# A change to a kernel

A Trainium2 kernel in raw Bass. Each change is traced through the code before it is run; then its result is given, and at the end why.

## The inputs

From the reference program:

~~~python
D_MODEL = 1024
BATCH = 1
SEQ = 512
DEPTH = 1
GRID_W = 64
CTX_LEN = 256
N_MIXERS = 4
EPS = 1e-6
N_MOD = 6
FNET_GROUPS = 4
FNET_GROUP_DIM = D_MODEL // FNET_GROUPS
NA_HEADS = 16
NA_HEAD_DIM = D_MODEL // NA_HEADS
NA_WIN_ROWS = 8
NA_WIN_COLS = 16
SG_CHUNK = 128
SG_GROUPS = 4
SG_DIM = D_MODEL
SG_GROUP_DIM = SG_DIM // SG_GROUPS
ATT_HEADS = 16
ATT_KV_HEADS = 4
ATT_GROUP = ATT_HEADS // ATT_KV_HEADS
ATT_HEAD_DIM = D_MODEL // ATT_HEADS
ATT_Q_BLOCK = 128
ROPE_THETA = 10000.0
FFN_DIM = 2816
FFN_CONV = 3
MIX_WIDTH = D_MODEL
RWKV_WIDTH = MIX_WIDTH // 2
POOL_WIDTH = MIX_WIDTH - RWKV_WIDTH
HEAD_SIZE = 64
N_HEADS = RWKV_WIDTH // HEAD_SIZE
D_DECAY_LORA = max(32, int(round(1.8 * RWKV_WIDTH ** 0.5 / 32)) * 32)
D_AAA_LORA = max(32, int(round(1.8 * RWKV_WIDTH ** 0.5 / 32)) * 32)
D_GATE_LORA = max(32, int(round(0.6 * RWKV_WIDTH ** 0.8 / 32)) * 32)
POOL_WINDOWS = (2, 4, 8, 16)
N_POOL_GROUPS = len(POOL_WINDOWS)
RWKV_COLS = sum(SPLIT_SIZES[:6])
def setup_inputs(seed=0):
    out = dict(first_inputs(seed))
    for name, value in second_inputs(seed + 1).items():
        if name != "x":
            out[name + "_2"] = value
    return out
def setup_inputs(seed=0):
    import zlib
    import numpy as np
    out = dict(_drawn_inputs(seed))
    spreads = {}
    factors = {'b_mod': 4.217,
     'g_norm_mix': 8.0,
     'g_norm_ffn': 7.515,
     'b_ffn_conv': 38.191,
     'w_lora_up_2': 7.835,
     'a0_2': 4.908,
     'ln_b_2': 8.0,
     'k_k_2': 3.08}
    for name, (base, spread) in spreads.items():
        noise = np.random.default_rng([zlib.crc32(name.encode()), seed]).standard_normal(out[name].shape)
        drawn = base * np.exp(spread * noise) if base else spread * noise
        out[name] = jnp.asarray(drawn.astype(out[name].dtype))
    for name, factor in factors.items():
        out[name] = (out[name] * factor).astype(out[name].dtype)
    return out
~~~

## The kernel

This version passes the check below. Parts that the changes do not touch are left out, as marked.

~~~python
from contextlib import ExitStack
import numpy as np
import concourse.bass as bass
from concourse import mybir
P = 128
T = 512
D = 1024
KT = D // P
F = 2816
FT = F // P
TT_ = T // P
FG = 256
# ... lines 13 to 30 left out
NSYS = 2 * NCP
IN_ORDER = [("wa", 0), ("gx", 0), ("k", 0), ("k", 1), ("k", 2), ("k", 3), ("v", 0), ("v", 1), ("r", 0), ("r", 1), ("pool", 0), ("r", 2),
            ("r", 3), ("v", 2), ("v", 3), ("pool", 1), ("pool", 2), ("pool", 3)]
IN_FIRST = {"wa": 1536, "gx": 1600, "k": 512, "r": 0, "v": 1024, "pool": 1696}
IN_STARTS = [IN_FIRST[name] + P * p for name, p in IN_ORDER]
IN_SHIFTED = [unit for unit in IN_ORDER if unit[0] != "pool"]
NRW = len(IN_SHIFTED)
IN_STARTS_RW = [IN_FIRST[name] + P * p for name, p in IN_SHIFTED]
U_DFT = 0
U_FNET = 1
U_UP0 = U_FNET + KT
U_DN0 = U_UP0 + 2 * FT
U_UP1 = U_DN0 + FT
U_DN1 = U_UP1 + 2 * FT
U_IN = U_DN1 + FT
U_OUT = U_IN + len(IN_STARTS)
U_UP2 = U_OUT + KT
U_DN2 = U_UP2 + 2 * FT
NU = U_DN2 + FT
RING = 4
AHEAD = 3
LOW_PARTS = 4
# ... lines 53 to 58 stand in the diff
F_POOL = 4
X0_POOL = 4
VEC = {}
NVEC = 0
for _name, _n in (("c", KT), ("b_mod", 6 * KT), ("g_mix", KT), ("g_ffn", KT), ("conv", 3 * FT), ("b_conv", FT),
                  ("g_ffn1", KT), ("g_in", KT), ("mu", len(IN_STARTS_RW)), ("w0", PAIRS), ("a0", PAIRS),
                  ("k_k", PAIRS), ("k_a", PAIRS), ("r_k", PAIRS), ("ln_w", PAIRS), ("ln_b", PAIRS),
                  ("pool_scale", len(WINDOWS)), ("g_ffn2", KT), ("g_mid", KT), ("g_last", KT), ("eps", 1), ("gn_eps", 1)):
    VEC[_name] = NVEC
    NVEC += _n
NCONST = 3 * P + len(WINDOWS) * PADW
NMASK = 2 * P
def seq_bank(m):
    return m % 7
ACC_BANK = 4
DC_BANK = 3
def high_turn(t):
    return t + 1 + (t > 1) + (t > 2)
def chan_bank(t):
    return (t + 1) % 7
def fnet_bank(m):
    return (2, 3, 6, 0, 1)[m % 5]
# ... lines 81 to 84 left out
STATS = ("f0", "mid", "f1", "x2", "f2")
# ... lines 86 to 88 left out
    last, turns, res = {}, {}, []
# ... lines 90 to 99 left out
        last[n] = i
# ... lines 101 to 103 left out
        self.bank, self.AA, self.MBR, self.MK, self.G1, self.BT, self.KT, self.VT = bank, AA, MBR, MK, G1, BT, KT, VT
        self.GH, self.MT, self.TT, self.X, self.S, self.RP = GH, MT, TT, X, S, RP
# ... lines 106 to 142 left out
def build(nc, a_vec, a_const, a_mask, a_x, a_xt, a_cs, a_wmod, a_w, a_lora, a_pool, out):
# ... lines 144 to 146 left out
    MUL, ADD, SUB, MAX = ALU.mult, ALU.add, ALU.subtract, ALU.max
    with ExitStack() as ctx:
# ... lines 149 to 163 left out
        xT = view("xT", [P, KT, T], o_x)
# ... lines 165 to 181 left out
        ident, ones, bones = const[:, 0:P], const[:, P:2 * P], const[:, 2 * P:3 * P]
# ... lines 183 to 186 left out
        def v(name, i=0, n=1):
            return vec[:, VEC[name] + i:VEC[name] + i + n]
# ... lines 189 to 227 left out
        o_tb = o_misc + 4 * 4 * T
        def tiles(name, first, n=1):
            return view(name, [P, n, T], o_hid + 4 * T * first)
        rAR = view("rAR", [P, 2, PAIRS, T], o_hid)
        rA, rR = rAR[:, 0, :, :], rAR[:, 1, :, :]
        rB, rK = tiles("rB", 8, 4), tiles("rK", 12, 4)
        rV, rBonus, rG = tiles("rV", 16, 4), tiles("rBonus", 20, 4), tiles("rG", 24, 4)
        pooled = tiles("pooled", 28, 4)
        pk = [tiles(f"pk{p}", n)[:, 0, :] for p, n in enumerate((32, 33, 30, 31))]
        sq = [t[:, 0, :] for t in (tiles("sq0", 34), tiles("sq1", 35), tiles("sq2", 18), tiles("sq3", 19))]
        rt, rkt = tiles("rt", 36, 2), tiles("rkt", 38, 2)
        wa, gx, scan_mask = tiles("wa", 39), tiles("gx", 40), tiles("scan_mask", 41)
        pads = view("pads", [P, 2, T + 4], o_misc + 4 * (T + PADW))
        lora = view("lora", [P, 2, RW], o_acc)
        g_lora = view("g_lora", [P, RW], o_tb)
        w_pool = view("w_pool", [P, len(WINDOWS), P], o_tb + 4 * T)
        pool_b = view("pool_b", [P, PADW + T], o_sums + 1280)
        pool_c = view("pool_c", [P, PADW + T], o_misc)
        pchunk = fresh("pchunk", [P, PAIRS, NCH])
        norms = fresh("norms", [P, PAIRS, NSYS])
        one_minus_mu = small[:, 0:NRW]
# ... lines 249 to 254 stand in the diff
        tri_m = view("tri_m", [P, SB, SB], o_hid + 32 * t4)
        tri_x = view("tri_x", [P, SB, SB], o_hid + 34 * t4)
        tri_p = view("tri_p", [P, SB * SB // 4], o_tb)
        off = view("off", [P, PAIRS * NSYS, SB], o_acc)
        cent = sumsq[:, P:2 * P]
        def half_set(n, **places):
            def w(name, shape):
                return view(f"{name}{n}", shape, places[name])
            return Buffers(
                bank=4 * n, AA=w("AA", [P, 4 * NCP, HS]), MBR=w("MBR", [P, 2, NCP, CH]), MK=w("MK", [P, 2, 2, NCP, CH]),
                G1=w("G1", [P, NCP, 2, P]), BT=w("BT", [P, T]), KT=w("KT", [P, T]), VT=w("VT", [P, T]), GH=w("GH", [P, 2, NSYS, HS]),
                MT=w("MT", [P, NCH, P]), TT=w("TT", [P, NSYS, CH]), X=w("X", [P, NSYS, CH]), S=w("S", [P, NCH, HS]), RP=w("RP", [P, T]))
        sets = [half_set(0, AA=o_act, MBR=o_act + 2 * t4, MK=o_act + 3 * t4, G1=o_act + 5 * t4, BT=o_act + 7 * t4, KT=o_act + 8 * t4, VT=o_act + 9 * t4,
                         GH=o_act + 10 * t4, MT=o_act + 12 * t4, RP=o_act + 14 * t4, TT=o_hid + 36 * t4, X=o_hid + 38 * t4, S=o_hid + 40 * t4),
                half_set(1, AA=o_whi + 6 * t4, G1=o_whi + 2 * t4, MBR=o_whi, VT=o_whi + t4, MT=o_whi + 4 * t4, MK=o_wlo, GH=o_wlo + 2 * t4,
                         RP=o_wlo + 4 * t4, BT=o_wlo + 6 * t4, KT=o_wlo + 7 * t4, TT=o_hid + 37 * t4, X=o_hid + 39 * t4, S=o_hid + 41 * t4)]
        masks = sumsq[:, 0:2 * CH].rearrange("p (k t) -> p k t", t=CH)
        def triangle_block(copy, p, e):
            r = slice(e * SB, (e + 1) * SB)
            copy(sets[p % 2].TT[r, :, e % 2 * SB:(e % 2 + 1) * SB].rearrange("q (h c) t -> q h c t", h=2), systems_of(tri_t, p)[r]).then_inc(sem("tri_blocks"), 1)
        def over_chunks(tile, n):
            return tile.unsqueeze(1).unsqueeze(1).to_broadcast([tile.shape[0], 2, n, tile.shape[1]])
        ps = ctx.enter_context(nc.psum_tensor("ps", [P, 8, T], f32))
        sems = {}
        def sem(name):
            if name not in sems:
                sems[name] = ctx.enter_context(nc.semaphore(name))
            return sems[name]
        raw_full = [sem(f"raw_full{i}") for i in range(RING)]
        wm_full = [sem(f"wm_full{i}") for i in range(15)]
        wm_place = wm_places()
        def wm_buf(n):
            tensor, first = [x for x in ((wm_ring, 0), (wm_early, 3), (wm_mid, 7), (wm_mid2, 13), (wm_late, 15)) if x[1] <= n][-1]
            return tensor[:, n - first, :]
        mod_accs = {SH1: (mod_acc, None), SC1: (mod_acc2, None), GT1: (mod_acc, SH1), SH2: (mod_acc3, None), SC2: (mod_acc, GT1), GT2: (mod_acc3, SH2)}
        def acc_of(vv):
            return mod_accs[vv][0][:, :]
        def running_sum(vv):
            return ps[:, ACC_BANK:ACC_BANK + 2, :].rearrange("p b t -> p (b t)") if vv in (GT1, SH2, SC2) else acc_of(vv)
        hi_done, lo_done = sem("hi_done"), sem("lo_done")
        unit_used = sem("unit_used")
        tensor_step, vector_step, scalar_step, pool_step = ([sem(f"{e}_step{i}") for i in range(2)] for e in ("tensor", "vector", "scalar", "pool"))
        v_chain, a_chain = sem("v_chain"), sem("a_chain")
        block = ctx.enter_context(nc.Block())
        def step_waits(eng, p):
            def on(sems_, steps):
                return lambda name: eng.wait_ge(sems_[p % 2], at(steps, p, name))
            return on(tensor_step, PE_STEPS), on(vector_step, VE_STEPS), on(scalar_step, AC_STEPS), lambda name: eng.wait_ge(pool_step[p % 2], pool_at(p, name))
        def ffn_sems(s):
            names = ["down_tile", "x_new", "nx_sq", "nx_sum"]
# ... lines 305 to 310 stand in the diff
            for t in range(TT_):
                sp.dma_start(x_tok[:, t, :], a_x[t * P:(t + 1) * P, :]).then_inc(sem(f"loaded_x{t}"), 16)
                sp.dma_start(cs_raw[:, t, 0:NSIN + 1], a_cs[:, t, 0:NSIN + 1]).then_inc(sem(f"loaded_cs{t}"), 16)
                sp.dma_start(cs_raw[:, t, NSIN + 1:NY], a_cs[:, t, NCOS + 1:NCOS + NSIN]).then_inc(sem(f"loaded_cs{t}"), 16)
            def load_unit(u):
                if u >= RING:
                    sp.wait_ge(lo_done, u - RING + 1)
                sp.dma_start(raw[:, u % RING, :], a_w[u]).then_inc(raw_full[u % RING], 16)
            def load_wm(i):
                n, flag, _, before = wm_place[i]
                if before == BY_COLUMN:
                    sp.wait_ge(sem("mod_mm"), mod_turn(SH1))
                elif before is not None:
                    sp.wait_ge(sem("wm_used"), sums_through(before))
                sp.dma_start(wm_buf(n), a_wmod[MOD_ORDER[i // KT] * KT + i % KT]).then_inc(wm_full[flag], 16)
            for i in range(2 * KT):
                load_wm(i)
                if i == 3:
                    sp.dma_start(const[:, :], a_const).then_inc(sem("loaded_once"), 16)
                if i == 6:
                    load_unit(0)
            for u in range(1, RING):
                load_unit(u)
            u = RING
            for i in range(2 * KT, 5 * KT):
                if i == 2 * KT:
                    sp.wait_ge(sem("seq_mm"), KT)
                load_wm(i)
                if i == 3 * KT - 1:
                    sp.wait_ge(sem("wm_used"), sums_through(2 * KT - 3))
                    sp.dma_start(xT[:, :, :], a_xt).then_inc(sem("loaded_once"), 16)
# ... lines 342 to 345 left out
            def load_through(first, last):
# ... lines 347 to 351 left out
                if turns > 1:
                    with sp.Fori(0, turns) as i:
                        for j in range(RING):
                            sp.wait_ge(lo_done, i * RING + (n + j - RING + 1))
                            sp.dma_start(raw[:, j, :], a_w[bass.ds(i * RING + (n + j), 1)].rearrange("a p n -> p (a n)")).then_inc(raw_full[j], 16)
                    n += turns * RING
                while n < last:
                    load_unit(n)
                    n += 1
            sp.wait_ge(sem("chan_mm"), KT + 1)
            for i in range(5 * KT, 5 * KT + 4):
                load_wm(i)
            load_through(u, U_UP0 + 7)
            for i in range(5 * KT + 4, 6 * KT - 1):
                load_wm(i)
            load_through(U_UP0 + 7, U_UP0 + 11)
            load_wm(6 * KT - 1)
            load_through(U_UP0 + 11, U_UP0 + 20)
            sp.wait_ge(sem("mod_mm"), 6)
            sp.dma_start(lora[:, :, :], a_lora[:, 0:2, :]).then_inc(sem("loaded_lora"), 16)
            sp.dma_start(g_lora[:, :], a_lora[:, 2, :]).then_inc(sem("loaded_lora"), 16)
            sp.dma_start(w_pool[:, :, :], a_pool).then_inc(sem("loaded_lora"), 16)
            load_through(U_UP0 + 20, U_IN + 6)
            sp.wait_ge(sem("stat"), turn_of("f1"))
            for o in range(2):
                q = slice(o * CH, (o + 1) * CH)
# ... lines 378 to 387 stand in the diff
                pool.wait_ge(hi_done, u + 1)
                for q in range(LOW_PARTS):
                    c = slice(q * D // LOW_PARTS, (q + 1) * D // LOW_PARTS)
                    ins = nc.gpsimd.tensor_tensor(w_lo[:, slot, c], raw[:, slot, c], w_hi[:, slot, c].bitcast(f32), SUB)
                    ins.then_inc(lo_done if q == LOW_PARTS - 1 else sem("lo_part"), 1)
            def low_through(first, last):
                n = first
                while n % RING and n < last:
                    low(n, n % RING)
                    n += 1
                turns = (last - n) // RING
                if turns > 1:
                    with pool.Fori(0, turns) as i:
                        for j in range(RING):
                            low(i * RING + (n + j), j)
                    n += turns * RING
                while n < last:
                    low(n, n % RING)
                    n += 1
            def sum_squares(stage, u):
                s, done = ffn_sems(stage), stage * FT
                for m in range(1, KT - stage):
# ... lines 410 to 412 left out
                    if m > 1:
                        pool.wait_ge(s["nx_sum"], m - 1)
                    nc.gpsimd.tensor_tensor(sumsq[:, :], sq_buf[:, 0, :] if m == 1 else sumsq[:, :], sq_buf[:, m, :], ADD).then_inc(s["nx_sum"], 1)
# ... lines 416 to 475 left out
            nc.gpsimd.tensor_tensor(cent, cent, ident, ADD).then_inc(sem("centre"), 1)
# ... lines 477 to 502 left out
            def second_factor(p):
# ... lines 504 to 508 left out
                for e in (0, 2):
                    r = slice(e * SB, (e + 1) * SB)
# ... lines 511 to 528 left out
            for b_ in (pool_b, pool_c):
                n_chain[0] += 1
                nc.gpsimd.memset(b_[:, 0:PADW], 0.0).then_inc(sem("pool_chain"), 1)
                pool.wait_ge(sem("pool_chain"), n_chain[0])
            for g in range(len(WINDOWS)):
                pooling(g, WINDOWS[g])
            second_factor(2)
            second_factor(3)
            gated(0)
            gated(1)
            gated(2)
            out_low("N")
            out_low("RO")
            out_low("RO")
            gated(3)
            out_low("Y")
            low_through(u_next, NU)
            f2 = ffn_sems(2)
            for h in range(2):
                x = slice(h * HALF, (h + 1) * HALF)
                for m in range(1, KT - h):
                    pool.wait_ge(f2["nx_sq"], h * KT + m + 1)
# ... lines 551 to 556 stand in the diff
                act.wait_ge(s, n)
            def high(u, slot, turn, first=False):
                act.wait_ge(raw_full[slot], 16 * (turn + 1))
                if not first:
                    act.wait_ge(unit_used, u - RING + 1)
                nc.scalar.activation(w_hi[:, slot, :], raw[:, slot, :], ACT.Copy).then_inc(hi_done, 1)
            def high_n(u):
                if u < NU:
                    high(u, u % RING, u // RING, u < RING)
            n_chain = [0]
            def chain(ins):
                n_chain[0] += 1
                ins.then_inc(a_chain, 1)
                act.wait_ge(a_chain, n_chain[0])
            after(sem("loaded_vec"), 16)
            nc.scalar.activation(c_silu, v("c", 0, KT), ACT.Silu).then_inc(sem("c_silu"), 1)
            nc.scalar.activation(small[:, 48:49], v("eps"), ACT.Sqrt)
            for t in range(TT_):
                after(sem(f"loaded_x{t}"), 16)
                chain(nc.scalar.activation(junk[:, :], x_tok[:, t, :], ACT.Square, accum_out=x_ss[:, t:t + 1]))
                nc.scalar.activation(x_ss[:, t:t + 1], x_ss[:, t:t + 1], ACT.Sqrt, bias=v("eps"), scale=1.0 / D).then_inc(sem("x_sd"), 1)
                nc.scalar.activation(xn_hi[:, t * D:(t + 1) * D], x_tok[:, t, :], ACT.Copy).then_inc(sem("in_hi"), 1)
                after(sem(f"loaded_cs{t}"), 32)
                after(sem("x_rstd"), t + 1)
                nc.scalar.activation(cs_hi[:, t * NY:(t + 1) * NY], cs_raw[:, t, :], ACT.Copy, scale=x_ss[:, t:t + 1]).then_inc(sem("in_hi"), 1)
            high_n(0)
            after(sem("cs_lo"), TT_)
            def y_out(m):
                after(sem("seq_mm"), m + 1)
                nc.scalar.activation(y_raw[:, m, :], ps[:, seq_bank(m), :], ACT.Copy).then_inc(sem("y_raw"), 1)
            def y_high(m):
                after(sem("y_raw"), m + 1)
                nc.scalar.activation(y_hi[:, m * NY + 1:(m + 1) * NY], y_raw[:, m, 1:NY], ACT.Copy, scale=gain[:, m:m + 1]).then_inc(sem("y_hi"), 1)
            def q_out(t):
# ... lines 591 to 593 left out
                nc.scalar.activation(q_buf[:, t % 4, :], ps[:, chan_bank(t), NSIN:T], ACT.Copy).then_inc(sem("q_new"), 1)
            def f_high(t):
                after(sem("f_new"), t + 1)
                nc.scalar.activation(act_hi[:, t, 1:T], f_buf[:, t, 1:T], ACT.Copy).then_inc(sem("f_hi"), 1)
            for m in range(KT - 1):
                y_out(m)
# ... lines 600 to 602 left out
            y_out(KT - 1)
# ... lines 604 to 613 left out
            nc.scalar.activation(dc_column(y_hi), y_dc, ACT.Copy).then_inc(sem("f_hi"), 1)
# ... lines 615 to 617 left out
            nc.scalar.activation(dc_tiles(act_hi), dc_products(), ACT.Copy).then_inc(sem("f_hi"), 1)
# ... lines 619 to 624 left out
            def squares(s_new, s_sq, m, dst, ready=None):
# ... lines 626 to 628 left out
                nc.scalar.activation(dst, xT[:, m, :], ACT.Square).then_inc(s_sq, 1)
# ... lines 630 to 637 left out
            def root(which):
                after(sem("stat"), turn_of(which))
                nc.scalar.activation(rstd[:, :], ps[:, 6, :], ACT.Sqrt, bias=v("eps"), scale=1.0 / D).then_inc(sem("sd"), 1)
            high_n(U_UP0 + AHEAD)
            after(sem("y_stat"), 1)
            nc.scalar.activation(norms[:, 0, 0:TT_], ps[:, 2, 0:TT_], ACT.Sqrt, bias=v("eps"), scale=1.0 / D).then_inc(sem("y_sd"), 1)
            after(sem("y_inv"), 1)
            nc.scalar.activation(x0_wide[:, :, :], norms[:, 0, 0:TT_].unsqueeze(2).to_broadcast([P, TT_, P]), ACT.Copy).then_inc(sem("y_wide"), 1)
# ... lines 646 to 648 left out
            def ffn(stage, u_up, u_dn):
                s, done = ffn_sems(stage), stage * FT
                def up_pair(i, first):
                    for q in range(2):
# ... lines 653 to 657 left out
                        if stage == 0:
# ... lines 659 to 661 left out
                            nc.scalar.activation(g_buf[:, q, :], ps[:, 2 * q, :], ACT.Identity, bias=b_conv(j), scale=tap(1, j)).then_inc(s["c1"], 1)
# ... lines 663 to 665 left out
                        nc.scalar.activation(hid_hi[:, bass.ds(j * T, T)], g_buf[:, q, :], ACT.Copy).then_inc(s["hid_hi"], 1)
# ... lines 667 to 675 left out
            def next_input(s, m, g):
                if m == KT - 1:
                    high_n(U_IN + 1)
                after(s["x_new"], m + 1)
                nc.scalar.activation(act_hi[:, m, :], xT[:, m, :], ACT.Copy, scale=v(g, m)).then_inc(s["nx_hi"], 1)
                nc.scalar.activation(sq_buf[:, m, :], xT[:, m, :], ACT.Square).then_inc(s["nx_sq"], 1)
# ... lines 682 to 687 left out
            for m in range(KT):
                if m == KT - 1:
                    high_n(U_UP1 + 1)
                after(s0["x_new"], m + 1)
                nc.scalar.activation(act_hi[:, m, :], xT[:, m, :], ACT.Copy, scale=g_both[:, m:m + 1]).then_inc(s0["nx_hi"], 1)
                nc.scalar.activation(sq_buf[:, m, :], xT[:, m, :], ACT.Square).then_inc(s0["nx_sq"], 1)
# ... lines 694 to 696 left out
            nc.scalar.activation(sumsq[:, :], ps[:, 6, :], ACT.Sqrt, bias=v("eps"), scale=1.0 / D).then_inc(sem("sd"), 1)
# ... lines 698 to 704 left out
            def own_share(name, p, dst):
# ... lines 706 to 711 left out
                nc.scalar.activation(dst, pads[:, i % 2, 1:T + 1], ACT.Copy, scale=one_minus_mu[:, i:i + 1]).then_inc(sem("in_part"), 1)
# ... lines 713 to 719 left out
            def key_gain(p):
                after(sem("za_read"), p + 1)
                nc.scalar.activation(rBonus[:, p, :], rB[:, p, :], ACT.Identity, bias=one_minus_ka[:, p:p + 1], scale=v("k_a", p)).then_inc(sem("key_gain"), 1)
            def exponentials(p):
                after(sem("cs_ready"), p + 1)
                chain(nc.scalar.activation(pchunk[:, p, :], rR[:, p, CH - 1:T:CH], ACT.Exp, scale=-KAPPA))
                nc.scalar.activation(rK[:, p, :], rR[:, p, :], ACT.Exp, scale=KAPPA)
                nc.scalar.activation(rA[:, p, :], rA[:, p, :], ACT.Exp, scale=-KAPPA).then_inc(sem("exps"), 1)
                nc.scalar.activation(rR[:, p, :], rR[:, p, :], ACT.Exp, scale=-KAPPA).then_inc(sem("exps"), 1)
            def key_square(p):
                in_new("k", p)
                nc.scalar.activation(sq[p], pk[p], ACT.Square, scale=v("k_k", p)).then_inc(sem("sq_ready"), 1)
# ... lines 732 to 734 left out
            def widen(p):
                after(sem("nr_inv"), 1)
                nc.scalar.activation(sq[p].rearrange("q (s k) -> q s k", k=HS), norms[:, p, :].unsqueeze(2).to_broadcast([P, NSYS, HS]), ACT.Copy).then_inc(sem("nr_wide"), 1)
            def gate_out(p):
                after(sem("g_mm"), p + 1)
                nc.scalar.activation(rG[:, p, :], ps[:, 6 + p % 2, :], ACT.Copy).then_inc(sem("g_read"), 1)
            def tri_out(pp):
                after(sem("tri_mm"), 2 * pp + 2)
                src = ps[:, 4 + 2 * pp:6 + 2 * pp, :].rearrange("q h (n t) -> q h n t", t=CH)
                dst = slice(pp * 2 * NSYS, (pp + 1) * 2 * NSYS)
                for e in range(4):
                    r = slice(e * SB, (e + 1) * SB)
                    ins = nc.scalar.activation(tri_g[r, dst, :].rearrange("q (h n) t -> q h n t", h=2), src[r, :, :, e % 2 * SB:(e % 2 + 1) * SB], ACT.Copy)
                ins.then_inc(sem("tri_left"), 1)
            def tri_off(pp):
                src = ps[:, 4 + 2 * pp:6 + 2 * pp, :].rearrange("q h (n t) -> q h n t", t=CH)
                dst = slice(pp * 2 * NSYS, (pp + 1) * 2 * NSYS)
                for e in range(2):
                    r = slice(e * CH, e * CH + SB)
                    for x in range(2):
                        q = slice(crossed(x, e) * CH, crossed(x, e) * CH + SB)
                        ins = nc.scalar.activation(off[r, dst, :].rearrange("q (h n x) t -> q h n x t", h=2, x=2)[:, :, :, x, :],
                                                   src[q, :, :, SB:CH].rearrange("q h (n x) t -> q h n x t", x=2)[:, :, :, x, :], ACT.Copy)
# ... lines 758 to 815 left out
            def pair(p):
# ... lines 817 to 822 left out
                def copy(name, dst, bank, *pattern, **sizes):
                    pe_did(name)
                    src = ps[:, b.bank + bank, :]
                    did(name, nc.scalar.activation(dst, src.rearrange(*pattern, **sizes) if pattern else src, ACT.Copy))
                return pe_did, ve_did, b, did, copy
            def front(p):
# ... lines 829 to 838 left out
                did("AVa", nc.scalar.activation(b.AA[:, 2 * NCP:3 * NCP, :], ps[:, b.bank + 2, 0:HALF].rearrange("q (s k) -> q s k", k=HS), ACT.Copy))
                yield
                pe_did("G1")
                did("G1a", nc.scalar.activation(b.G1[:, 0:2, :, :], ps[:, b.bank, :].rearrange("q (c h t) -> q c h t", c=2, h=2), ACT.Copy))
# ... lines 843 to 846 left out
                did("Wa", nc.scalar.activation(b.W[:, 0:2, :, :], ps[:, b.bank + 2, :].rearrange("q (c h t) -> q c h t", c=2, h=2), ACT.Copy))
                yield
                pe_did("GH")
                did("GHa", nc.scalar.activation(b.GH[:, :, 0:4, :], ps[:, b.bank, :].rearrange("q (s g k) -> q g s k", s=4, g=2), ACT.Copy))
            def back(p):
                pe_did, ve_did, b, did, copy = pair(p)
                def state(c):
                    pe_did("N" if c == 0 else f"S{c}")
                    o = c // 2 * HS
                    did(f"S{c}", nc.scalar.activation(b.S[:, c, :], ps[:, b.bank + 2 + c % 2, o:o + HS], ACT.Copy, scale=pchunk[:, p, c:c + 1]))
# ... lines 857 to 865 left out
                for name, o in (("sq1", 1), ("sq", 0)):
# ... lines 867 to 870 left out
                    did(name, nc.scalar.activation(rK[:, p, :].rearrange("q (c o t) -> q o c t", o=2, t=CH)[:, o, :, :],
                                                   ps[:, b.bank + o, HALF:].rearrange("q (c t) -> q c t", t=CH), ACT.Square))
                yield
                pe_did("var")
                did("sd", nc.scalar.activation(norms[:, p, :], ps[:, b.bank + 2, 0:NSYS], ACT.Sqrt, bias=v("gn_eps"), scale=1.0 / HS))
                yield
                ve_did("inv")
                did("wide", nc.scalar.activation(rK[:, p, :].rearrange("q (s k) -> q s k", k=HS), norms[:, p, :].unsqueeze(2).to_broadcast([P, NSYS, HS]), ACT.Copy))
            def mix_hi(p):
                nc.scalar.activation(act_hi[:, p, :], rG[:, p, :], ACT.Copy).then_inc(sem("mix_hi"), 1)
            def pool_hi(g):
                after(sem("pool_mm"), g + 1)
                nc.scalar.activation(act_hi[:, PAIRS + g, :], ps[:, g, :], ACT.Copy, scale=v("pool_scale", g)).then_inc(sem("pool_hi"), 1)
# ... lines 884 to 914 left out
            def x2_high(m):
                after(sem("act_free"), m + 1)
                after(sem("x2_new"), m + 1)
                nc.scalar.activation(act_hi[:, m, :], xT[:, m, :], ACT.Copy, scale=v("g_ffn2", m)).then_inc(sem("x2_hi"), 1)
# ... lines 919 to 921 left out
                x2_square(m)
            for m in range(KT):
                if m == 2:
                    high_n(U_OUT + KT - 1 + AHEAD)
                x2_high(m)
            x2_square(KT - 1)
            root("x2")
            ffn(2, U_UP2, U_DN2)
            s2 = ffn_sems(2)
            def y_root(h):
                after(sem("y_stat"), h + 2)
                nc.scalar.activation(norms[:, h, 0:2], ps[:, 0, 0:2], ACT.Sqrt, bias=v("eps"), scale=1.0 / D).then_inc(sem("y_sd"), 1)
            def y_widen(h):
                after(sem("y_inv"), h + 2)
                nc.scalar.activation(y_wide[:, h, :, :], norms[:, h, 0:2].unsqueeze(2).to_broadcast([P, 2, P]), ACT.Copy).then_inc(sem("y_wide"), 1)
            after(s2["silu"], 3 * FT)
            nc.scalar.activation(norms[:, 0, 0:1], v("eps"), ACT.Sqrt)
            for h in range(2):
                x = slice(h * HALF, (h + 1) * HALF)
                for m in range(KT):
                    after(s2["x_new"], h * KT + m + 1)
                    nc.scalar.activation(sq_buf[:, m, x], xT[:, m, x], ACT.Square).then_inc(s2["nx_sq"], 1)
# ... lines 944 to 951 stand in the diff
            count = {}
            def chain(ins, name=None):
                s = v_chain if name is None else sem(name)
                count[name] = count.get(name, 0) + 1
                ins.then_inc(s, 1)
                ve.wait_ge(s, count[name])
            def tt(o, a, b, op, name=None):
                chain(nc.vector.tensor_tensor(o, a, b, op), name)
            def stt(o, a, s, b, op0, op1, name=None):
                chain(nc.vector.scalar_tensor_tensor(o, a, s, b, op0, op1), name)
            def tsc(o, a, s1, s2, op0, op1, name=None):
                chain(nc.vector.tensor_scalar(o, a, s1, s2, op0, op1), name)
            def x_inverse(t):
                after(sem("x_sd"), t + 1)
                chain(nc.vector.reciprocal(x_ss[:, t:t + 1], x_ss[:, t:t + 1]), "x_rstd")
            def x_low(t):
                x = slice(t * D, (t + 1) * D)
                after(sem("in_hi"), 2 * t + 1)
                tt(xn_lo[:, x], x_tok[:, t, :], xn_hi[:, x].bitcast(f32), SUB)
            def cs_low(t):
                x = slice(t * NY, (t + 1) * NY)
                after(sem("in_hi"), 2 * t + 2)
# ... lines 974 to 1055 left out
            for m in range(KT):
                after(unit_used, U_FNET + m + 1)
                stt(xT[:, m, :], ps[:, fnet_bank(m), :], mod(GT1, m), xT[:, m, :], MUL, ADD, "x0_new")
# ... lines 1059 to 1077 left out
            after(sem("y_bc"), 1)
            for m in range(KT):
                stt(t_buf[:, m % 2, :], xT[:, m, :], gain2[:, m:m + 1], ps[:, 6, :], MUL, MUL, "t_new")
# ... lines 1081 to 1083 left out
            def ffn(stage, u_up):
# ... lines 1085 to 1121 left out
                if stage == 1:
                    ve.wait_ge(sem("sd"), turn_of("f0"))
                    chain(nc.vector.reciprocal(sumsq[:, :], sumsq[:, :]))
                    for m in range(KT):
                        stt(xT[:, m, :], xT[:, m, :], v("g_mid", m), sumsq[:, :], MUL, MUL)
# ... lines 1127 to 1129 left out
            def next_x(stage, scale, g):
                s, f = ffn_sems(stage), f"f{stage}_"
                gains = g_both if stage == 0 else None if g is None else v(g, 0, KT)
                def low(m):
                    after(s["nx_hi"], m + 1)
                    stt(act_lo[:, m, :], xT[:, m, :], gains[:, m:m + 1], act_hi[:, m, :].bitcast(f32), MUL, SUB, f + "nx_lo")
                def add_square(m):
                    after(s["nx_sq"], m + 1)
                    tt(sumsq[:, :], sumsq[:, :], sq_buf[:, m, :], ADD, f + "nx_sum")
                for m in range(KT):
                    after(s["down_tile"], m + 1)
                    stt(xT[:, m, :], ps[:, m, :], mod(GT2, m) if scale is None else scale, xT[:, m, :], MUL, ADD, f + "x_new")
# ... lines 1142 to 1145 left out
                if gains is None:
                    add_square(KT - 1)
                    inverse("f2", f + "rstd")
# ... lines 1149 to 1151 left out
                if stage == 1:
                    after(s["nx_sum"], KT - 2)
# ... lines 1154 to 1283 left out
            def pair(p):
# ... lines 1285 to 1292 left out
                def by_half(k, first):
                    return ps[:, b.bank + k:b.bank + k + 2, first:first + HALF].rearrange("q o (c t) -> q o c t", t=CH)
                return pe_did, ac_did, b, did, bank, by_half
            def front(p):
# ... lines 1297 to 1307 left out
                did("AVb", nc.vector.tensor_copy(b.AA[:, 3 * NCP:4 * NCP, :], ps[:, b.bank + 3, 0:HALF].rearrange("q (s k) -> q s k", k=HS)))
# ... lines 1309 to 1326 left out
            def back(p):
                pe_did, ac_did, b, did, bank, by_half = pair(p)
                heads = [(slice(h * HS, (h + 1) * HS)) for h in range(2)]
                pe_did("MT")
                after(sem("cleared"), cleared_through(f"MT{p % 2}"))
                for r in heads:
                    ins = nc.vector.tensor_tensor(b.MT[r, :, r].rearrange("q (c o) t -> q o c t", o=2), by_half(0, 0)[r], over_chunks(ident[r, r], NCP), ADD)
# ... lines 1334 to 1342 left out
                for name, o in (("y0", 0), ("y", 1)):
# ... lines 1344 to 1347 left out
                    did(name, nc.vector.tensor_copy(y.rearrange("q (c o t) -> q o c t", o=2, t=CH)[:, o, :, :], bank(o)[:, HALF:].rearrange("q (c t) -> q c t", t=CH)))
# ... lines 1349 to 1373 left out
            def x2_new(m):
                after(unit_used, U_OUT + m + 1)
                tt(xT[:, m, :], ps[:, m % 4, :], xT[:, m, :], ADD, "x2_new")
# ... lines 1377 to 1379 left out
            def x2_low(m):
                after(sem("x2_hi"), m + 1)
                stt(act_lo[:, m, :], xT[:, m, :], v("g_ffn2", m), act_hi[:, m, :].bitcast(f32), MUL, SUB, "x2_lo")
# ... lines 1383 to 1393 left out
            s2 = ffn_sems(2)
            def x_out(h, m):
                x = slice(h * HALF, (h + 1) * HALF)
                after(s2["down_tile"], h * KT + m + 1)
                nc.vector.scalar_tensor_tensor(xT[:, m, x], ps[:, m, x], 0.5, xT[:, m, x], MUL, ADD).then_inc(s2["x_new"], 1)
            def y_inverse(h):
                after(sem("y_sd"), h + 2)
                nc.vector.reciprocal(norms[:, h, 0:2], norms[:, h, 0:2]).then_inc(sem("y_inv"), 1)
            def y_tile(h, m):
                x = slice(h * HALF, (h + 1) * HALF)
                after(sem("y_bc"), h + 2)
                after(s2["x_new"], h * KT + m + 1)
                nc.vector.scalar_tensor_tensor(act_out[:, m, x], xT[:, m, x], v("g_last", m), ps[:, 1 + h, 0:HALF], MUL, MUL).then_inc(sem("y_out"), 1)
            for m in range(KT):
                x_out(0, m)
            n = 0
            for m in range(KT):
                x_out(1, m)
                if m == Y_ROOT - 1:
                    y_inverse(0)
                if m >= Y_WIDE and m < KT - 1:
                    y_tile(0, n)
                    y_tile(0, n + 1)
                    n += 2
# ... lines 1418 to 1424 stand in the diff
            after = pe.wait_ge
            def three(o, wh, wl, xh, xl, start, stop, **check):
                nc.tensor.matmul(o, wh, xh, start=start, stop=False, **check)
                nc.tensor.matmul(o, wh, xl, start=False, stop=False, **check)
                return nc.tensor.matmul(o, wl, xh, start=False, stop=stop, **check)
            def blk(slot, b):
                return w_hi[:, slot, b * P:(b + 1) * P], w_lo[:, slot, b * P:(b + 1) * P]
            def keep_busy(bank, n):
                for _ in range(n):
                    nc.tensor.matmul(ps[:, bank, 0:3 * P], ones, const[:, 0:3 * P], start=True, stop=True)
            def mod_column(vv, m):
                if m == 0:
                    after(sem("wm_used"), sums_through(KT * mod_turn(vv) - 1))
                    if mod_turn(vv) > 1:
                        after(sem("mod_read"), mod_turn(vv) - 1)
                width = P if vv in MOD_COLUMN else 1
                o = mod_place(vv) + m
                last = nc.tensor.matmul(ps[:, 7, o:o + width], acc_of(vv)[:, m * P:(m + 1) * P], ones[:, 0:width], start=True, stop=True)
                if m == KT - 1:
                    last.then_inc(sem("mod_mm"), 1)
            def mod_columns(vv):
                for m in range(KT):
                    mod_column(vv, m)
            def seq(m, k):
                w = slice(k * D + m * P, k * D + (m + 1) * P)
                x = slice(k * NY, (k + 1) * NY)
# ... lines 1451 to 1465 left out
            for t in range(KT):
# ... lines 1467 to 1471 left out
                for f, c0 in ((0, 1), (1, NSIN)):
                    for kk in range(2):
                        x = slice((2 * g + kk) * NY + c0, (2 * g + kk) * NY + c0 + NSIN)
# ... lines 1475 to 1484 left out
            for mm in range(2):
                for kk in range(2):
                    x = slice(kk, KT, 2)
# ... lines 1488 to 1526 left out
            after(sem("y_wide"), 1)
            for t in range(TT_):
                last = nc.tensor.transpose(ps[:, 6, t * P:(t + 1) * P], x0_wide[:, t, :], ident)
            last.then_inc(sem("y_bc"), 1)
            keep_busy(ACC_BANK, 3)
            def ffn(stage, u_up, u_dn, ready, mid, owed=None):
# ... lines 1533 to 1585 left out
                for kt in range(1, 4):
                    down(kt, u_dn + kt, (u_dn + kt) % RING, slice(kt * T, (kt + 1) * T), False, False)
# ... lines 1588 to 1591 left out
                for kt in range(4 * turns, FT - LAST_KT):
                    down(kt, u_dn + kt, (u_dn + kt) % RING, slice(kt * T, (kt + 1) * T), False, False)
# ... lines 1594 to 1597 left out
                def tile(m, kt):
                    x = slice(kt * T, (kt + 1) * T)
# ... lines 1600 to 1606 left out
            def part(u, kt, m, h, stop):
                x = slice(kt * T + h * HALF, kt * T + (h + 1) * HALF)
                return three(ps[:, m, h * HALF:(h + 1) * HALF], *blk(u % RING, m), hid_hi[:, x], hid_lo[:, x], False, stop, skip_group_check=h == 1)
            def last_tiles(s, u_dn):
                after(s["hid_lo"], 3 * FT)
                for kt in range(FT - LAST_KT, FT - 2):
                    after(lo_done, u_dn + kt + 1)
                    for m in range(KT):
                        part(u_dn + kt, kt, m, 0, False)
                for m in range(KT):
                    for kt in (FT - 2, FT - 1):
                        if m == 0:
                            after(lo_done, u_dn + kt + 1)
                        last = part(u_dn + kt, kt, m, 0, kt == FT - 1)
                    last.then_inc(s["down_tile"], 1)
                for m in range(KT):
                    after(s["x_new"], m + 1)
                    for kt in range(FT - LAST_KT, FT):
                        last = part(u_dn + kt, kt, m, 1, kt == FT - 1)
                    last.then_inc(s["down_tile"], 1)
                    if m == Y_ROOT - 1:
                        after(s["nx_sum"], KT - 1)
                        after(s["x_new"], KT + 1)
                        y_stat([sumsq[:, 0:HALF]])
                    if m == Y_WIDE - 1:
                        after(s["x_new"], KT + 2)
                        y_spread(0)
                after(s["nx_sum"], 2 * KT - 3)
                after(s["nx_sq"], 2 * KT)
                y_stat([sumsq[:, HALF:T], sq_buf[:, KT - 1, HALF:T]])
                after(s["x_new"], KT + 3)
                y_spread(1)
            def y_stat(parts):
                for t in range(2):
                    for i, sums in enumerate(parts):
                        last = nc.tensor.matmul(ps[:, 0, t:t + 1], sums[:, t * P:(t + 1) * P], ones[:, 0:1], start=i == 0, stop=i == len(parts) - 1)
                last.then_inc(sem("y_stat"), 1)
            def y_spread(h):
                after(sem("y_wide"), h + 2)
                for t in range(2):
                    last = nc.tensor.transpose(ps[:, 1 + h, t * P:(t + 1) * P], y_wide[:, h, t, :], ident)
                last.then_inc(sem("y_bc"), 1)
            ffn(0, U_UP0, U_DN0, tile_by_tile(sem("a_lo")), lambda: mod_columns(GT2))
            s0, s1, s2 = (ffn_sems(i) for i in range(3))
            def mid_stats():
                after(s0["x_new"], KT)
                stat(s0["nx_sum"], KT - 1)
                stat(sem("mid_sum"), KT - 1, 7, mid_sq[:, :])
            ffn(1, U_UP1, U_DN1, tile_by_tile(s0["nx_lo"]), mid_stats, given_back(s0["down_tile"], LAST_KT))
            def decay_product(p):
                b = 4 + 2 * (p % 2)
                cols = slice(p * P, (p + 1) * P)
                after(sem("wa_ready"), 1)
                after(sem("loaded_lora"), 48)
                if p >= 2:
                    after(sem("za_read"), p - 1)
                for k in range(2):
                    r = slice(k * SB, (k + 1) * SB)
                    last = nc.tensor.matmul(ps[:, b + k, :], lora[r, k, cols], wa[r, 0, :], start=True, stop=True)
                last.then_inc(sem("za_mm"), 1)
            def gate_product(p):
                after(sem("g_in"), 1)
                after(sem("za_read"), PAIRS)
                if p > 1:
                    after(sem("g_read"), p - 1)
                nc.tensor.matmul(ps[:, 6 + p % 2, :], g_lora[:, p * P:(p + 1) * P], gx[:, 0, :], start=True, stop=True).then_inc(sem("g_mm"), 1)
            def key_sums(pp):
# ... lines 1674 to 1679 left out
            def key_scale(p):
# ... lines 1681 to 1683 left out
                for t in range(TT_):
                    last = nc.tensor.transpose(ps[:, 4 + p, t * P:(t + 1) * P], sq[p][:, t * P:(t + 1) * P], ident)
                last.then_inc(sem("bc_mm"), 1)
            def triangle_grams(p):
                b = 4 + 2 * (p // 2)
                after(sem("removed"), 2 * (p // 2) + 2)
                for c in range(NCP):
                    for odd in range(2):
                        for h in range(2):
                            r, cols = slice(h * HS, (h + 1) * HS), slice(c * P + odd * CH, c * P + (odd + 1) * CH)
# ... lines 1694 to 1751 left out
            halves = [slice(o * CH, (o + 1) * CH) for o in range(2)]
            heads = [slice(h * HS, (h + 1) * HS) for h in range(2)]
            CHUNKS = [(c, o, slice(c * P + o * CH, c * P + (o + 1) * CH)) for c in range(NCP) for o in range(2)]
            def front(p):
                ve_did, ac_did, po_did, b, did, bank, solved, tok = pair(p)
                def token_major(name, src, k):
                    for c in range(NCP):
                        cols = slice(c * P, (c + 1) * P)
                        last = nc.tensor.transpose(bank(k)[:, cols], src[:, p, cols], ident)
# ... lines 1761 to 1769 left out
                for c in range(NCP):
                    cols = slice(c * P, (c + 1) * P)
# ... lines 1772 to 1776 left out
                for c in range(NCP):
                    cols = slice(c * P, (c + 1) * P)
                    if c % 2 == 0:
                        last = nc.tensor.transpose(bank(1)[:, cols], rA[:, p, cols], ident)
                    else:
                        for o in range(2):
                            first = c * P + o * CH
                            last = nc.tensor.matmul(bank(1)[halves[crossed(c, o)], cols], rA[:, p, first:first + CH], ident, start=True, stop=True)
# ... lines 1785 to 1846 left out
            def back(p):
# ... lines 1848 to 1872 left out
                for c in range(NCP):
                    for lhs, rhs, first in ((lambda o, h: solved(1, c, o, h), lambda o, h: b.MBR[halves[o], h, c, :], True), (lambda o, h: tok(b.VT, c, halves[o], h), lambda o, h: b.MK[halves[o], 1, h, c, :], False)):
                        for o, q in enumerate(halves):
                            for h, r in enumerate(heads):
                                last = nc.tensor.matmul(ps[r, b.bank + o, HALF + c * CH:HALF + (c + 1) * CH], lhs(o, h), rhs(o, h), start=first and c == 0, stop=not first, skip_group_check=c > 0)
# ... lines 1878 to 1885 left out
                for n in range(2 * (NCH - 1)):
                    h, c = Y_ORDER[n]
                    r = heads[h]
                    o = HALF + c // 2 * CH
# ... lines 1890 to 1898 left out
                for t in range(TT_):
                    last = nc.tensor.transpose(bank(3)[:, t * P:(t + 1) * P], rK[:, p, t * P:(t + 1) * P], ident)
# ... lines 1901 to 1999 left out
~~~

## The check

Each version is built for the chip and then run in the instruction-level simulator with its race detector on. The run must end, and the outputs must be finite and agree with the reference within bounds. A version can fail by a data race, a semaphore race, a deadlock, NaN or inf, wrong values, a read of memory that it has not written, or a refusal by the build. The simulator fills memory that was never written with NaN and refuses most reads of bytes that still belong to an earlier tile. The race detector takes semaphore waits and drains, with what follows from them, as order. Queue order serves between TensorE's matmuls and transposes, except in the row-tile case below; on another engine it does not order a compute instruction's write after an earlier compute instruction's read, whatever the distance. It also counts as data races, when nothing orders them, two engines on one PSUM bank and 32-partition quadrant, reads included; two matmuls from different row tiles of one tiling mode into one bank and quadrant; and two Pool instructions in which different Q7 cores both read or both write the same 16 partitions, the cores being counted from each operand's start partition. A wait on an engine's compute instruction covers its earlier compute instructions. Most reads of SBUF or PSUM bytes last written under another tensor's name are refused, padding included.

## Change 1, to the kernel above

~~~diff
--- before.py
+++ after.py
@@ -53,6 +53,7 @@
 HALF = T // 2
 LAST_KT = 3
 Y_ROOT, Y_WIDE = 3, 5
+Y_POOL = KT - 2
 SQ_LAG = 3
 SUMS_BEHIND = (0, 0, 2, 0, 3, 5, 3, 0)
 UNITS_BEHIND = {23: 1, 27: 1, 29: 1, 31: 1, 33: 1, 34: 1, 36: 1, 38: 1}
@@ -249,6 +250,7 @@
         assert place[0] <= nc.sbuf_usable_end, (place[0], nc.sbuf_usable_end)
         act_out = view("act_out", [P, KT, T], o_act)
         y_wide = view("y_wide", [P, 2, 2, P], o_hid + 4 * 9 * T)
+        y_row = y_wide[:, 0, :, :].rearrange("p a t -> p (a t)")
         t4 = 4 * T
         tri_g = view("tri_g", [P, PAIRS * NSYS, SB], o_hid + 42 * t4)
         tri_t = view("tri_t", [P, PAIRS * NSYS, SB], o_hid + 42 * t4)
@@ -305,6 +307,9 @@
             names += ["c1", "c2"] if s == 0 else ["val_read"]
             names += ["nx_hi", "nx_lo"] if s < 2 else ["rstd"]
             return {n: sem(f"f{s}_{n}") for n in names} | {n: sem(f"f_{n}") for n in ("act_in", "silu", "hid", "hid_hi", "hid_lo")}
+        def stored_pair(m, h):
+            x = slice(h * HALF, (h + 1) * HALF)
+            return out[m * P:(m + 2) * P, x].rearrange("(a p) t -> p a t", a=2), act_out[:, m:m + 2, x]
         @block.sync
         def _(sp):
             sp.dma_start(vec[:, :], a_vec).then_inc(sem("loaded_vec"), 16)
@@ -378,10 +383,10 @@
                 sp.dma_start(masks[q], a_mask[q, P:P + NMASK].rearrange("p (k t) -> p k t", t=P)[:, :, q]).then_inc(sem("loaded_masks"), 16)
             load_through(U_IN + 6, NU)
             for h in range(2):
-                for m in range(KT):
-                    sp.wait_ge(sem("y_out"), h * KT + m + 1)
-                    sp.dma_start(out[m * P:(m + 1) * P, h * HALF:(h + 1) * HALF], act_out[:, m, h * HALF:(h + 1) * HALF]).then_inc(sem("stored"), 16)
-            sp.wait_ge(sem("stored"), 16 * 2 * KT)
+                for m in range(0, KT if h == 0 else Y_POOL, 2):
+                    sp.wait_ge(sem("y_out"), h * KT + m + 2)
+                    sp.dma_start(*stored_pair(m, h)).then_inc(sem("stored"), 16)
+            sp.wait_ge(sem("stored"), 16 * KT)
         @block.gpsimd
         def _(pool):
             def low(u, slot):
@@ -551,6 +556,9 @@
                     if m > 1:
                         pool.wait_ge(f2["nx_sum"], h * (KT - 1) + m - 1)
                     nc.gpsimd.tensor_tensor(sumsq[:, x], sq_buf[:, 0, x] if m == 1 else sumsq[:, x], sq_buf[:, m, x], ADD).then_inc(f2["nx_sum"], 1)
+            pool.wait_ge(sem("y_row"), KT - Y_POOL + 1)
+            for m in range(Y_POOL, KT):
+                nc.gpsimd.tensor_tensor(act_out[:, m, HALF:T], act_out[:, m, HALF:T], y_row, MUL).then_inc(f2["nx_sum"], 1)
         @block.scalar
         def _(act):
             def after(s, n):
@@ -944,8 +952,14 @@
                     if h and m == Y_ROOT - 1:
                         y_root(0)
                         y_widen(0)
+            for m in range(Y_POOL, KT):
+                nc.scalar.activation(act_out[:, m, HALF:T], xT[:, m, HALF:T], ACT.Copy, scale=v("g_last", m)).then_inc(sem("y_row"), 1)
             y_root(1)
             y_widen(1)
+            after(sem("y_bc"), 3)
+            nc.scalar.activation(y_row, ps[:, 2, 0:HALF], ACT.Copy).then_inc(sem("y_row"), 1)
+            after(s2["nx_sum"], 2 * KT - 3 + KT - Y_POOL)
+            act.dma_start(*stored_pair(Y_POOL, 1)).then_inc(sem("stored"), 16)
         @block.vector
         def _(ve):
             after = ve.wait_ge
@@ -1418,7 +1432,7 @@
             for m in range(n, KT):
                 y_tile(0, m)
             y_inverse(1)
-            for m in range(KT):
+            for m in range(Y_POOL):
                 y_tile(1, m)
         @block.tensor
         def _(pe):
~~~

### Trace

1. The hunks in order.
- `Y_POOL = KT - 2` = 6.
- `y_row`: a [P, 256] slice of `y_wide[:, 0, :, :]`, same tensor name.
- `stored_pair(m, h)`: two tiles of `out` and `act_out` per DMA.
- Sync: paired stores, h=0 for m 0,2,4,6 and h=1 for m 0,2,4; waits on `y_out`; final `stored` wait.
- Pool: waits on `y_row`, scales `act_out[:, 6..7, HALF:T]` in place, increments `f2_nx_sum`.
- Scalar: two scaled copies into `act_out`, a copy of bank 2 into `y_row`, a wait on `nx_sum`, a store from the ACT queue.
- Vector: `y_tile(1, m)` for m 0..5 only.

2. `y_out` and `stored`. Vector increments `y_out` 8 times for h=0 and 6 for h=1, reaching 14. Sync waits `h * KT + m + 2`: 2, 4, 6, 8, then 10, 12, 14. Each value covers tiles m and m+1, and all increments come from Vector. Stores: 7 from Sync and 1 from ACT, 16 each, total 128 = `16 * KT`. The final wait asks for the full total, so only all eight completions meet it. Tiles covered: h=0 all eight, h=1 tiles 0..5 by Sync and 6..7 by ACT. The SBUF side keeps the partition in dim 0 and the rearrange is on the DRAM side, so the access pattern is legal.

3. The `y_row` semaphore. Scalar increments it twice for the copies and once for the bank copy, total 3. Pool waits for `KT - Y_POOL + 1` = 3, the full count from one engine. Pool's two multiplies touch tiles 6 and 7, which are disjoint; every operand starts at partition 0, so each Q7 core keeps its own 16 partitions. Both inputs are in SBUF, legal for Pool.

4. `nx_sum` in stage 2. Pool's loop `range(1, KT - h)` increments 7 times for h=0 and 6 times for h=1, reaching 13. This agrees with TensorE's `after(s["nx_sum"], 2 * KT - 3)`. The new multiplies bring it to 14 and 15. Scalar waits for 13 + 2 = 15, the last multiply, and that wait covers the earlier one. Can the new increments meet TensorE's wait for 13? They follow `y_row` ≥ 3, which follows `y_bc` ≥ 3, which TensorE raises after its wait for 13 has passed. No cycle forms either: `y_bc` 3 needs `y_wide` 3, raised by `y_widen(1)` ahead of the new `y_bc` wait. The store reads finished tiles.

5. The scaled copies into `act_out[:, 6..7, HALF:T]`. They read `xT[:, m, HALF:T]`; the square loop just before ended with `after(s2["x_new"], 16)`, so both tiles are final. Vector writes only `[0:HALF]` and tiles 0..5 of the second half, disjoint from these. `act_out` sits at `o_act`; earlier readers of that region in the up phase lie before the down tiles that `x_new` 16 follows. The placement of `act_hi` is in lines left out. The values are x · g_last · rstd, the same product as `y_tile`.

6. The write of `y_row` over `y_wide[:, 0]`. The readers are the transposes of `y_spread(0)`, which raise `y_bc` to 2. The wait `after(sem("y_bc"), 3)` is on a later TensorE instruction and covers them. The earlier writer `y_widen(0)` raised `y_wide` to 2, which `y_spread(0)` waited for. That overwrite is ordered.

7. The read of PSUM bank 2 by Scalar: `nc.scalar.activation(y_row, ps[:, 2, 0:HALF], ACT.Copy)`. `y_spread(1)` writes `ps[:, 1 + h, ...]` = bank 2, columns 0..255, and raises `y_bc` to 3 (1 from the x0 spread, 2 from `y_spread(0)`). The read after the write is ordered by `after(sem("y_bc"), 3)`. Who else touches bank 2 from then on? `y_tile(1, m)` waits `after(sem("y_bc"), h + 2)` = 3 and reads `ps[:, 1 + h, 0:HALF]` = bank 2, all 128 partitions, for m = 0..5. Both engines are released by the same increment.

8. Is anything between the two readers? Vector's waits before `y_tile(1, 0)`: `y_sd` ≥ 3 in `y_inverse(1)`, raised by `y_root(1)`, which Scalar issues before the new copy, so it says nothing about that copy; then `y_bc` ≥ 3 and `x_new` ≥ 9, its own earlier instruction. Later tiles wait `x_new` 10..14. None of these waits on `y_row`. Scalar's waits before the copy: `y_stat` 3, `y_inv` 3 (Vector's reciprocal, issued before any `y_tile(1, m)`), and `y_bc` 3. None waits on `y_out`. All these lines are printed, in the diff context or the listing. The Scalar read and the six Vector reads of bank 2 are unordered in both directions, on all four quadrants. The check counts two engines on one bank and quadrant as a data race, reads included. The Trainium skill, in PSUM — Partial Sum Buffer, states that a ScalarE read against a VectorE read of one bank and quadrant raises a collision error and can return wrong data. Before the change only Vector read bank 2 after `y_spread(1)`.

9. Remaining places. The removed `y_tile(1, 6)` and `y_tile(1, 7)` carried waits on `y_bc` 3 and `x_new` 15 and 16; their roles pass to the waits in steps 3 and 5. Pool's in-place multiply follows Scalar's write through `y_row` 3. No new space is allocated, since `y_row` reuses `y_wide`. A DMA from the ACT queue is a plain fp32 copy with an increment of 16.

10. Weighing. The counts on `y_out`, `stored`, `y_row` and `nx_sum` all close, no deadlock appears, and the values would agree with the reference. The one open place is bank 2, read by Scalar and Vector after the same `y_bc` increment with no wait linking them. The missing order does not depend on the schedule, so the forecast is a data race, a PSUM bank conflict at the copy into `y_row`.

Verdict before the run: it fails with a data race (chance of passing: 4 in 100).

### Result

The version failed with a data race.

~~~text
PsumBankConflict: PSUM bank conflict (core 0): DVE READ(ps) and the earlier Activation READ(ps) both use PSUM bank 2, partitions 0-31, and nothing orders them: the earlier instruction is Activation instruction #706 and engine DVE is only synchronized with Activation instructions through #705.
Prior Instruction I-2240 : ACT Activation wait:S[y_bc]>=3 out=[dt.float32@y_wide_112_set:[[512, 128], [1, 256]]] in=[dt.float32@ps_set+1024:[[4096, 128], [1, 256]], 0, 1, 0] func=ActivationFunctionType.Copy  update:S[y_row]++1
Current Instruction I-3755 : DVE TensorScalarPtr wait:S[f2_x_new]>=9 out=[dt.float32@act_out_111_set+256:[[4096, 128], [1, 256]]] in=[dt.float32@xT_52_set+256:[[4096, 128], [1, 256]], dt.float32@vec_59_set+238:[[248, 128], [1, 1]], dt.float32@ps_set+1024:[[4096, 128], [1, 256]]] op0=AluOpType.mult reverse0=False op1=AluOpType.mult reverse1=False apply_transpose=False is_tensor_scalar_addr=False is_scalar_tensor_tensor=True is_tensor_tensor_scan=False negate_second_output=False  update:S[y_out]++1
~~~

## Trying a fix

Steps 7 and 8 found it: Activation #706 (I-2240) and DVE I-3755 both read PSUM bank 2 after `y_bc` 3, and DVE knows Activation only through #705. The repair must order them; a Vector wait on `y_row` keeps Pool's share parallel.

~~~diff
--- before.py
+++ after.py
@@ -1433,4 +1433,5 @@
                 y_tile(0, m)
             y_inverse(1)
+            after(sem("y_row"), KT - Y_POOL + 1)
             for m in range(Y_POOL):
                 y_tile(1, m)
~~~

`y_row` reaches 3 only when the copy of bank 2 completes, so all six `y_tile(1, m)` reads follow it. No cycle arises: the copy needs `y_inv` 3 and `x_new` 16, both raised earlier on Vector, and `y_bc` 3. The wait asks for the full count of 3 from one engine. The remaining risk is a fault in `act_out` or the paired stores that the conflict hid, which seems small. Chance of passing: 92 in 100.

The patched version passed the check.

The run confirms the order on `y_row`: a pass in the simulator's check, not on a chip. The wait cures the fault. It gives up the overlap of ScalarE's copy with VectorE's six second-half tiles; Pool's share, the paired stores and the ACT store stay. "The repair must order them" is too strong, since the rule goes by bank and quadrant, so separate banks would also do.

## Why change 1 failed

The deciding rule is in the check and in the Trainium skill, PSUM — Partial Sum Buffer: two engines on one PSUM bank and 32-partition quadrant need an order between them, reads included. Before the change only VectorE read bank 2 after `y_spread(1)`, so its wait on the transposes was enough.

A chip run could go wrong too, where the two reads overlap in time: that page reports a collision error for overlapping ScalarE and VectorE reads, and that colliding readers mostly get wrong data (not run on a chip here).

The trace in hindsight. The forecast before the first run was right, and steps 7 and 8 decided it. The counts recompute: `y_out` 14, `stored` 128, `y_row` 3, `nx_sum` 13 then 15.

Step 5 rested on left-out lines for the placement of `act_hi` and the earlier users of `o_act`. Step 9 took the store's fp32 type from a declaration left out; the message shows `act_out` as float32. The patched version keeps the lines of steps 2 to 5 and adds one wait on VectorE, so its pass settles those doubts for the simulator only.

To carry over. When a change lets a second engine read or write a PSUM bank and quadrant, list every engine that uses them and look for an order between each two accesses, by a wait of one on the other or through a third engine. A shared wait on the producer does not order two readers; a wait of one reader on the other's completion does, and a separate bank, with its own earlier uses waited for, removes the conflict.
